# A change to a kernel

A Trainium2 kernel in raw Bass. Each change is traced through the code before it is run; then its result is given, and at the end why.

## The inputs

From the reference program:

~~~python
D_MODEL = 2048
BATCH = 1
SEQ = 256
DEPTH = 2
CHUNK = 64
N_MIXERS = 2
N_ATTN_LAYERS = (DEPTH + 1) // 2
N_SGU_LAYERS = DEPTH // 2
HEAD_DIM = 64
N_HEADS = D_MODEL // HEAD_DIM
N_KV_HEADS = 4
GROUP = N_HEADS // N_KV_HEADS
Q_WIDTH = N_HEADS * HEAD_DIM
KV_WIDTH = N_KV_HEADS * HEAD_DIM
QKV_WIDTH = Q_WIDTH + 2 * KV_WIDTH
WINDOW = 128
WINDOW_CHUNKS = WINDOW // CHUNK
BAND = WINDOW_CHUNKS * CHUNK
ROT_DIM = HEAD_DIM // 4
ROPE_THETA = 500000.0
NEG_INF = -1e30
SGU_BLOCK = 128
SGU_WIDTH = D_MODEL
SGU_GROUPS = 8
SGU_GROUP_DIM = SGU_WIDTH // SGU_GROUPS
D_FF = 4 * D_MODEL
NORM_EPS = 1e-6
POS_OFFSET_MAX = 65536
kernel_name = "hybrid_swa_sink_gmlp_trunk"
_drawn_inputs = setup_inputs
def setup_inputs(seed: int = 0) -> dict:
    key = jax.random.key(seed)
    ks = jax.random.split(key, 16)
    f32 = jnp.float32
    x = jax.random.normal(ks[0], (BATCH, SEQ, D_MODEL), f32)
    offsets = jax.random.randint(ks[1], (BATCH, 1), 0, POS_OFFSET_MAX, dtype=jnp.int32)
    positions = offsets + jnp.arange(SEQ, dtype=jnp.int32)[None, :]
    norm_gains = 1.0 + 0.05 * jax.random.normal(ks[2], (DEPTH, 4, D_MODEL), f32)
    attn_w_qkv = jax.random.normal(ks[3], (N_ATTN_LAYERS, D_MODEL, QKV_WIDTH), f32) * D_MODEL ** -0.5
    attn_w_o = jax.random.normal(ks[4], (N_ATTN_LAYERS, Q_WIDTH, D_MODEL), f32) * Q_WIDTH ** -0.5
    attn_sinks = jax.random.normal(ks[5], (N_ATTN_LAYERS, N_HEADS), f32)
    sgu_w_in = jax.random.normal(ks[6], (N_SGU_LAYERS, D_MODEL, 2 * SGU_WIDTH), f32) * D_MODEL ** -0.5
    sgu_ln_g = 1.0 + 0.05 * jax.random.normal(ks[7], (N_SGU_LAYERS, SGU_WIDTH), f32)
    sgu_ln_b = 0.02 * jax.random.normal(ks[8], (N_SGU_LAYERS, SGU_WIDTH), f32)
    sgu_w_s = jax.random.normal(ks[9], (N_SGU_LAYERS, SGU_GROUPS, SGU_BLOCK, SGU_BLOCK), f32) * SGU_BLOCK ** -0.5
    sgu_b_s = 0.1 * jax.random.normal(ks[10], (N_SGU_LAYERS, SGU_GROUPS, SGU_BLOCK), f32)
    sgu_w_out = jax.random.normal(ks[11], (N_SGU_LAYERS, SGU_WIDTH, D_MODEL), f32) * SGU_WIDTH ** -0.5
    mlp_w_up = jax.random.normal(ks[12], (DEPTH, D_MODEL, D_FF), f32) * D_MODEL ** -0.5
    mlp_w_down = jax.random.normal(ks[13], (DEPTH, D_FF, D_MODEL), f32) * D_FF ** -0.5
    return {"x": x, "positions": positions, "norm_gains": norm_gains,
            "attn_w_qkv": attn_w_qkv, "attn_w_o": attn_w_o, "attn_sinks": attn_sinks,
            "sgu_w_in": sgu_w_in, "sgu_ln_g": sgu_ln_g, "sgu_ln_b": sgu_ln_b,
            "sgu_w_s": sgu_w_s, "sgu_b_s": sgu_b_s, "sgu_w_out": sgu_w_out,
            "mlp_w_up": mlp_w_up, "mlp_w_down": mlp_w_down}
def setup_inputs(seed=0):
    import zlib
    import numpy as np
    out = dict(_drawn_inputs(seed))
    spreads = {}
    factors = {'attn_sinks': 6.809, 'sgu_ln_b': 5.769}
    for name, (base, spread) in spreads.items():
        noise = np.random.default_rng([zlib.crc32(name.encode()), seed]).standard_normal(out[name].shape)
        drawn = base * np.exp(spread * noise) if base else spread * noise
        out[name] = __import__('jax').numpy.asarray(drawn.astype(out[name].dtype))
    for name, factor in factors.items():
        out[name] = (out[name] * factor).astype(out[name].dtype)
    return out
~~~

## The kernel

This version passes the check below. Parts that the changes do not touch are left out, as marked.

~~~python
import math
from contextlib import ExitStack, contextmanager
import numpy as np
import concourse.bass as bass
from concourse import mybir
F32 = mybir.dt.float32
F32R = mybir.dt.float32r
I32 = mybir.dt.int32
ALU = mybir.AluOpType
ACT = mybir.ActivationFunctionType
AX_X = mybir.AxisListType.X
P = 128
SEQ = 256
TOK = SEQ // P
D = 2048
KB = D // P
COL = 512
NB = D // COL
SLAB_KB = 2
SLAB = SLAB_KB * COL
RAW_SLOTS = 4
SLOTS = 8
LEAD = 3
PAIRS = KB // SLAB_KB // 2
QUARTERS = 4
HEADS, HD, KVH = 32, 64, 4
GROUP = HEADS // KVH
PAIRED = GROUP // 2
CHUNK = 64
ROT = HD // 4
HALF = ROT // 2
THETA = 500000.0
SG = 8
# ... lines 34 to 40 stand in the diff
B_V = B_MLP0 + 2 * NB * QUARTERS
B_U, B_OUT = B_V + NB, B_V + 2 * NB
B_MLP1 = B_V + 3 * NB
BLOCKS = B_MLP1 + 2 * NB * QUARTERS
T_MLP0 = 2 * UNITS
T_V = T_MLP0 + 2 * NB * QUARTERS
T_U = T_V + UNITS
T_MLP1 = T_U + 2 * NB + UNITS
TWO_PI = 2 * math.pi
PI_1 = 6.28125
PI_2 = float(np.float32(math.floor((TWO_PI - PI_1) * 2.0 ** 19) / 2.0 ** 19))
PI_3 = float(np.float32(TWO_PI - PI_1 - PI_2))
ROUNDER = 1.5 * 2.0 ** 23
PI_MAX = float(np.nextafter(np.float32(math.pi), np.float32(0)))
class Chain:
    def __init__(self, eng, sem):
        self.eng, self.sem, self.n = eng, sem, 0
    def link(self, ins):
        self.n = self.n + 1
        ins.then_inc(self.sem, 1)
        self.eng.wait_ge(self.sem, self.n)
    @contextmanager
    def loop(self, start, end, links):
        before = self.n
        with self.eng.Fori(start, end) as i:
            self.n = (i - start) * links + before
            yield i
        self.n = before + (end - start) * links
def trunk(nc, x, positions, gains, w_qkv, w_o, sinks, w_in, ln_g, ln_b, w_s, b_s, w_out, w_up, w_down, out):
    ctx = ExitStack()
    with ctx:
# ... lines 72 to 79 left out
        a_hi = sb("a_hi", [P, KB, SEQ], F32R)
        a_lo = sb("a_lo", [P, KB, SEQ], F32R)
        b_hi = sb("b_hi", [P, KB, SEQ], F32R)
        b_lo = sb("b_lo", [P, KB, SEQ], F32R)
# ... lines 84 to 91 left out
        gain_cols = sb("gain_cols", [P, 8 * KB])
# ... lines 93 to 134 left out
        tb = [bank("t0"), bank("t1")]
# ... lines 136 to 154 left out
        t_hi = sem("t_hi")
        t_lo = sem("t_lo")
# ... lines 157 to 159 left out
        y_scaled = sem("y_scaled")
# ... lines 161 to 192 left out
        def at_least(eng, sem_, value):
            if not isinstance(value, int) or value > 0:
                eng.wait_ge(sem_, value)
# ... lines 196 to 205 left out
        def _(sp):
# ... lines 207 to 210 left out
            def load_block(blk, w, col, kb0=0, slabs=range(2 * PAIRS)):
                rows = w.rearrange("(k p) n -> p k n", p=P)
                for i in slabs:
                    at_least(sp, lo_made, blk * (2 * PAIRS) + (i + 1 - RAW_SLOTS))
                    src = rows[:, bass.ds(kb0 + i * SLAB_KB, SLAB_KB), bass.ds(col, COL)]
                    sp.dma_start(w_raw[:, i % RAW_SLOTS, :].rearrange("p (k n) -> p k n", k=SLAB_KB), src
                                 ).then_inc(slab_landed[i % RAW_SLOTS], 16)
            def load_mlp(base, layer):
                for q0, q1 in ((0, 1), (1, QUARTERS)):
                    with sp.Fori(q0, q1) as q:
                        with sp.Fori(0, NB) as j:
                            load_block(q * (2 * NB) + j + base, w_up[layer], q * D + j * COL)
                        with sp.Fori(0, NB) as j:
                            load_block(q * (2 * NB) + j + (base + NB), w_down[layer], j * COL, q * KB)
# ... lines 225 to 243 left out
            for n in range(UNITS):
# ... lines 245 to 248 left out
            sp.wait_ge(out_stored, 16 * UNITS)
        @block.gpsimd
        def _(pool):
# ... lines 252 to 262 left out
            pool.wait_ge(y_scaled, 2 * NB)
# ... lines 264 to 266 left out
            pool.wait_ge(y_scaled, 4 * NB)
            load_row(2, gain[:, :], ln_g[0])
            pool.dma_start(ws_raw, w_s[0].rearrange("g i j -> i g j")).then_inc(ws_landed, 16)
            pool.wait_ge(normed, 2 * NB)
            load_row(4, gain[:, :], gains[1, 1])
            pool.wait_ge(y_scaled, 6 * NB)
            load_row(5, gain[:, :], gains[1, 3])
        @block.tensor
        def _(pe):
            def multiply_slab(blk, x_hi, x_lo, i, t):
                if i == 0:
                    at_least(pe, acc_free, blk * 2 + (t - 1))
                if t == 0:
                    pe.wait_ge(lo_made, blk * (2 * PAIRS) + (i + 1))
                for k in range(SLAB_KB):
                    kb = i * SLAB_KB + k
                    tok = slice(t * P, (t + 1) * P)
                    col = slice(k * COL, (k + 1) * COL)
                    w1, w2 = w_hi[:, i % SLOTS, col], w_lo[:, i % SLOTS, col]
                    nc.tensor.matmul(acc[t][:, :], lhsT=x_hi[:, kb, tok], rhs=w1, start=(kb == 0), stop=False)
                    nc.tensor.matmul(acc[t][:, :], lhsT=x_hi[:, kb, tok], rhs=w2, start=False, stop=False)
                    last = nc.tensor.matmul(acc[t][:, :], lhsT=x_lo[:, kb, tok], rhs=w1,
                                            start=False, stop=(kb == KB - 1))
                if t == 1:
                    last.then_inc(slab_used, 1)
                elif i == 2 * PAIRS - 1:
                    last.then_inc(half_done, 1)
            def multiply(blk, x_hi, x_lo, pair, t):
                for i in (2 * pair, 2 * pair + 1):
# ... lines 296 to 302 stand in the diff
            def transpose_unit(n, use0, first_layer=False):
                pair, t = UNIT[n]
                if first_layer:
# ... lines 306 to 312 stand in the diff
                last.then_inc(t_filled, 1)
            def last_block(blk, use0=None):
                for pair in (0, 1):
                    for t in range(TOK):
                        multiply(blk, b_hi, b_lo, pair, t)
                for t in range(TOK):
                    for i in range(4, 8):
# ... lines 320 to 337 stand in the diff
                for pair in range(PAIRS):
                    for half in range(TOK):
                        multiply(blk, x_hi, x_lo, pair, half)
                        for step in (hooks or {}).get((pair, half), ()):
                            step()
            def transpose_q(g, t):
                pe.wait_ge(rotated, g + 2)
                for hp in range(PAIRED):
                    last = nc.tensor.transpose(tb[t][:, hp * P:(hp + 1) * P], s[:, t, hp * P:(hp + 1) * P],
                                               ident[:, :])
                last.then_inc(qt_filled, 1)
            def score(g, half):
                pe.wait_ge(qt_copied_dve, g + 1)
                pe.wait_ge(qt_copied_act, g + 1)
                for i in range(2):
                    c = 2 * half + i
                    nk, k0 = keys(c)
                    for e in range(2):
                        for a in range(2):
                            row = slice(e * HD, (e + 1) * HD)
                            last = nc.tensor.matmul(scores[:, e, (2 * i + a) * P:(2 * i + a) * P + nk],
                                                    lhsT=qT[row, c, 2 * a:2 * a + 2, :].rearrange("p h n -> p (h n)"),
                                                    rhs=k_cur[row, k0:k0 + nk], start=True, stop=True)
                last.then_inc(scores_made, 1)
            def transpose_p(g, half):
                pe.wait_ge(probs_made, g * 2 + (half + 1))
                for i in (1, 0):
                    nk, _ = keys(2 * half + i)
                    for m in range(PAIRED):
                        last = nc.tensor.transpose(tb[i][0:nk, m * P:(m + 1) * P],
# ... lines 368 to 385 left out
                }
                if in_o:
                    hooks[2, 1] += [lambda: transpose_p(g, 1), lambda: weigh_v(g, 1),
                                    lambda: pe.wait_ge(o_lo, 2 * KVH)]
                else:
                    hooks[3, 0] = [lambda: transpose_p(g, 1)]
                    hooks[3, 1] = [lambda: weigh_v(g, 1)]
                return hooks
            def mlp(base, layer, use0, then):
                def up_to_b(q, j, t):
                    use = q * (2 * NB) + j * 2 + (use0 + UNITS + t)
                    transpose_s(t, use, squared, q * (2 * NB) + j * 2 + (2 * NB * QUARTERS * layer + t + 1))
                def both(q, j):
                    return {(0, 0): [lambda: up_to_b(q, j, 0)], (0, 1): [lambda: up_to_b(q, j, 1)]}
                def quarter(q, blk, first, then=None, last=False):
                    if first:
                        first_block(blk, use0)
                    else:
                        plain_block(blk, a_hi, a_lo)
                    with pe.Fori(1, NB) as j:
                        plain_block(blk + j, a_hi, a_lo, both(q, j - 1))
                    down(q, blk + NB, 0, both(q, NB - 1))
                    with pe.Fori(1, NB - 1 if last else NB) as j:
                        down(q, blk + (NB + j), j, None)
                    if last:
                        last_block(blk + 2 * NB - 1, then)
# ... lines 412 to 418 stand in the diff
                                step()
                quarter(0, base, True)
                with pe.Fori(1, QUARTERS - 1) as q:
                    quarter(q, q * (2 * NB) + base, False)
                quarter(QUARTERS - 1, base + (QUARTERS - 1) * 2 * NB, False, then, True)
            pe.wait_ge(consts_made, 2)
            pe.wait_ge(gains_landed, 16)
            nc.tensor.transpose(sc[0][:, 0:P], gain_rows[:, :], ident[:, :]).then_inc(small_filled, 1)
            first_block(B_KV, 0, first_layer=True)
            def transpose_k(t):
                pe.wait_ge(rotated, 1)
                for g in range(KVH):
                    last = nc.tensor.transpose(tb[t][:, g * P:(g + 1) * P], k_sb[:, t, g * P:(g + 1) * P],
                                               ident[:, :])
                last.then_inc(kt_filled, 1)
            plain_block(B_Q, a_hi, a_lo, {(0, 0): [lambda: transpose_k(0)], (0, 1): [lambda: transpose_k(1)]})
            pe.wait_ge(kt_copied, 2)
            with pe.Fori(0, KVH - 1) as g:
                plain_block(g + (B_Q + 1), a_hi, a_lo, attend(g))
            pe.wait_ge(o_lo, 2 * (KVH - 1))
            plain_block(B_WO, b_hi, b_lo, attend(KVH - 1, in_o=True))
            with pe.Fori(1, NB - 1) as j:
                plain_block(j + B_WO, b_hi, b_lo)
            last_block(B_WO + NB - 1, UNITS)
            mlp(B_MLP0, 0, UNITS, T_V)
            first_block(B_V, T_V)
            with pe.Fori(1, NB) as j:
                plain_block(j + B_V, a_hi, a_lo)
            def transpose_ws():
                pe.wait_ge(ws_landed, 32)
                for g in range(SG):
                    last = nc.tensor.transpose(sc[g // 4][:, (g % 4) * P:(g % 4 + 1) * P], ws_raw[:, g, :],
                                               ident[:, :])
                last.then_inc(small_filled, 1)
                nc.tensor.transpose(ob[0][:, 0:SG], bs_rows[:, :], ident[0:SG, 0:SG]).then_inc(small_filled, 1)
            def gate(c):
                for t in range(TOK):
                    pe.wait_ge(normed, 2 * c + t + 1)
                    at_least(pe, gates_ready, 2 * (c - 1) + t + 1)
                    for i in range(2):
                        g = 2 * c + i
                        last = nc.tensor.matmul(sc[t][:, i * SGD:(i + 1) * SGD], lhsT=wsT[:, g, :],
                                                rhs=y[:, t, g * SGD:(g + 1) * SGD], start=True, stop=True)
                    last.then_inc(gates_made, 1)
            def first_gates():
                pe.wait_ge(small_copied, 4)
                pe.wait_ge(ws_masked, 1)
                gate(0)
            plain_block(B_U, a_hi, a_lo, {
                (0, 0): [transpose_ws], (1, 0): [first_gates], (2, 0): [lambda: gate(1)],
                (3, 0): [lambda: gate(2)], (3, 1): [lambda: gate(3)]})
            def u_to_b(j, t):
                transpose_s(t, j * 2 + (T_U + t), gated, j * 2 + (t + 1))
            with pe.Fori(1, NB) as j:
# ... lines 473 to 479 stand in the diff
            with pe.Fori(1, NB - 1) as j:
                plain_block(j + B_OUT, b_hi, b_lo)
            last_block(B_OUT + NB - 1, T_MLP1 - UNITS)
            mlp(B_MLP1, 1, T_MLP1 - UNITS, None)
        @block.scalar
        def _(act):
            def split_slabs(blk, pair):
                for i in (2 * pair, 2 * pair + 1):
                    act.wait_ge(slab_landed[i % RAW_SLOTS],
                                blk * (32 * PAIRS // RAW_SLOTS) + 16 * (i // RAW_SLOTS + 1))
                    at_least(act, slab_used, blk * (2 * PAIRS) + (i + 1 - SLOTS))
                    nc.scalar.activation(w_hi[:, i % SLOTS, :], w_raw[:, i % RAW_SLOTS, :], ACT.Copy).then_inc(hi_made, 1)
            def split_ahead(blk, pair):
                if not (isinstance(blk, int) and blk == BLOCKS - 1 and pair + LEAD >= PAIRS):
                    split_slabs(*after_pair(blk, pair))
            def split_unit(n, use0, norm):
                pair, t = UNIT[n]
# ... lines 497 to 509 stand in the diff
                nc.scalar.activation(root[:, tok], mean_sq[:, tok], ACT.Sqrt).then_inc(norm_root, 1)
            norms = [0]
            def square_h(t, part):
                f = slice(part * D // 2, (part + 1) * D // 2)
                nc.scalar.activation(b_hi[:, 8 * part + 4 * t:8 * part + 4 * t + 4, :].rearrange("p k n -> p (k n)"),
                                     h[:, t, f], ACT.Square, accum_out=pre_ssq[:, part, t:t + 1]).then_inc(norm_sum, 1)
            def first_block(blk, use0, norm, layer0=False):
                h0 = h_seen[0]
                h_seen[0] += 0 if layer0 else UNITS
                def square(t, part):
                    if layer0:
                        for c in (2 * part, 2 * part + 1):
                            act.wait_ge(x_landed[c], 16)
                    else:
                        act.wait_ge(h_ready, h0 + UNIT.index((2 * part + 1, t)) + 1)
                    square_h(t, part)
                if layer0:
                    split_unit(0, use0, norm)
                    split_slabs(0, 0)
# ... lines 529 to 550 stand in the diff
            def read_out(blk, t, dst, func):
                product_done(act, blk, t)
                return nc.scalar.activation(dst, acc[t][:, :], func, scale=r_in[:, t:t + 1])
            def square_y(blk, j, t, n):
                act.wait_ge(acc_free, blk * 2 + (t + 1))
                at_least(act, y_squared, j * TOK + (n + t))
                nc.scalar.activation(junk[:, :], y[:, t, bass.ds(j * COL, COL)], ACT.Square,
                                     accum_out=ssq[:, t, bass.ds(j, 1)]).then_inc(y_squared, 1)
            def product_to_y(base, j, n=None):
                for pair in range(PAIRS):
                    split_ahead(base + j, pair)
                if n is not None:
                    for t in range(TOK):
                        square_y(base + j, j, t, n)
            def last_block(blk, n, then=None):
                for pair in range(PAIRS - 1):
                    split_ahead(blk, pair)
                square_y(blk, NB - 1, 0, n)
# ... lines 569 to 578 stand in the diff
                    for t in range(TOK):
                        n = q * (2 * NB) + j * 2 + (sq0 + t + 1)
                        read_out(blk, t, s[:, t, :], ACT.Relu).then_inc(acc_free, 1)
                        act.wait_ge(acc_free, blk * 2 + (t + 1))
                        nc.scalar.activation(s[:, t, :], s[:, t, :], ACT.Square).then_inc(squared, 1)
                def up_splits(q, j):
                    for t in range(TOK):
                        split_s(t, q * (2 * NB) + j * 2 + (use0 + UNITS + t), j * 4)
                def quarter(q, blk, first, last):
                    if first:
                        first_block(blk, use0, 4 * layer + 2)
                    else:
                        for pair in range(PAIRS):
                            split_ahead(blk, pair)
                    if first:
                        act.wait_ge(norm_done, norms[0])
                    up_evac(q, blk, 0)
                    with act.Fori(1, NB) as j:
                        split_ahead(blk + j, 0)
                        up_splits(q, j - 1)
                        for pair in range(1, PAIRS):
                            split_ahead(blk + j, pair)
                        up_evac(q, blk + j, j)
                    split_ahead(blk + NB, 0)
                    up_splits(q, NB - 1)
                    for pair in range(1, PAIRS):
                        split_ahead(blk + NB, pair)
# ... lines 606 to 608 left out
                    if last:
                        with act.Fori(1, NB - 1) as j:
                            product_to_y(blk + NB, j, n)
                        last_block(blk + 2 * NB - 1, n, then)
# ... lines 613 to 627 left out
            nc.scalar.activation(gain_cols[:, :], sc[0][:, 0:P], ACT.Copy).then_inc(small_copied, 1)
# ... lines 629 to 631 left out
            for t in range(TOK):
                product_done(act, B_KV, t)
                once = acc[t][:, 0:256].rearrange("p (g d) -> p g d", g=KVH)
                nc.scalar.activation(k_sb[:, t, :].rearrange("p (g e d) -> p g e d", g=KVH, e=2),
                                     once.unsqueeze(2).to_broadcast([P, KVH, 2, HD]), ACT.Copy,
                                     scale=r_in[:, t:t + 1]).then_inc(qkv_evac, 1)
                nc.scalar.activation(v_band[:, 2 * t, :], acc[t][:, 256:512], ACT.Copy, scale=r_in[:, t:t + 1]
# ... lines 639 to 641 left out
            def q_evac(blk, t):
                read_out(blk, t, s[:, t, :], ACT.Copy).then_inc(acc_free, 1)
            split_ahead(B_Q, 0)
            for t in range(TOK):
                act.wait_ge(kt_filled, t + 1)
                nc.scalar.activation(kT[:, :, t * P:(t + 1) * P],
                                     tb[t][:, :].rearrange("p (g n) -> p g n", g=KVH), ACT.Copy
# ... lines 649 to 653 left out
            def copy_qT(g):
                act.wait_ge(qt_filled, g * 2 + 1)
                nc.scalar.activation(qT[:, 0:2, :, :].rearrange("p c h n -> p h c n"),
                                     tb[0][:, :].rearrange("p (h c n) -> p h c n", h=PAIRED, c=2), ACT.Copy
                                     ).then_inc(qt_copied_act, 1)
            def exponentials(g, half):
                act.wait_ge(max_made, g * 2 + (half + 1))
                for i in range(2):
                    nk, _ = keys(2 * half + i)
                    for m in range(PAIRED):
                        e, a = m // 2, m % 2
                        nc.scalar.activation(probs[:, i, m * P:m * P + nk],
                                             scores[:, e, (2 * i + a) * P:(2 * i + a) * P + nk], ACT.Exp,
                                             bias=neg_max[:, i, m:m + 1], scale=SCALE,
                                             accum_out=p_sum[:, i, m:m + 1])
                nc.scalar.activation(sink_exp[:, :, :], sink_arg[:, :, :], ACT.Exp).then_inc(exp_made, 1)
            def copy_pT(g, half):
                act.wait_ge(pt_filled, g * 2 + (half + 1))
                for i in range(2):
                    nk, _ = keys(2 * half + i)
                    last = nc.scalar.activation(pT[0:nk, i, :], tb[i][0:nk, :], ACT.Copy)
                last.then_inc(pt_copied, 1)
            def split_o(g, half):
                act.wait_ge(o_filled, g * 2 + (half + 1))
                for i in range(2):
                    c = 2 * half + i
                    last = nc.scalar.activation(b_hi[:, bass.ds(g * PAIRED, PAIRED), c * CHUNK:(c + 1) * CHUNK],
                                                ob[i][:, 0:256].rearrange("p (h n) -> p h n", h=PAIRED), ACT.Copy)
# ... lines 682 to 708 left out
            last_block(B_WO + NB - 1, 0, (UNITS, 2))
            mlp(B_MLP0, 0, UNITS, 2 * NB, (T_V, 4))
# ... lines 711 to 726 left out
            for i in range(2):
                full = sc[i][:, :].rearrange("p (g n) -> p g n", g=4)
                nc.scalar.activation(wsT[0:CHUNK, 4 * i:4 * i + 4, :], full[0:CHUNK], ACT.Copy)
                nc.scalar.activation(wsT[CHUNK:P, 4 * i:4 * i + 4, CHUNK:P], full[CHUNK:P, :, CHUNK:P],
                                     ACT.Copy).then_inc(small_copied, 1)
            act.wait_ge(small_filled, 3)
            nc.scalar.activation(bs_cols[:, :], ob[0][:, 0:SG], ACT.Copy).then_inc(small_copied, 1)
# ... lines 734 to 736 left out
            with act.Fori(1, NB) as j:
                split_ahead(j + B_U, 0)
                for t in range(TOK):
                    split_s(t, (j - 1) * 2 + (T_U + t), (j - 1) * 4)
                for pair in range(1, PAIRS):
                    split_ahead(j + B_U, pair)
                u_evac(j)
            split_ahead(B_OUT, 0)
            for t in range(TOK):
                split_s(t, 2 * (NB - 1) + T_U + t, 4 * (NB - 1))
            for pair in range(1, PAIRS):
                split_ahead(B_OUT, pair)
            for t in range(TOK):
                square_y(B_OUT, 0, t, 4 * NB)
            nc.scalar.activation(warm[:, :], ident[:, 0:1], ACT.Sqrt)
            with act.Fori(1, NB - 1) as j:
                product_to_y(B_OUT, j, 4 * NB)
            last_block(B_OUT + NB - 1, 4 * NB, (T_MLP1 - UNITS, 6))
            mlp(B_MLP1, 1, T_MLP1 - UNITS, 6 * NB, None)
        @block.vector
        def _(dve):
            chain = Chain(dve, dve_chain)
            link = chain.link
            norms, sums, squares, seen_h = [0], [0], [0], [0]
            def split_slabs(blk, pair):
                for i in (2 * pair, 2 * pair + 1):
                    dve.wait_ge(hi_made, blk * (2 * PAIRS) + (i + 1))
                    nc.vector.tensor_tensor(w_lo[:, i % SLOTS, :], w_raw[:, i % RAW_SLOTS, :],
                                            w_hi[:, i % SLOTS, :].bitcast(F32), ALU.subtract).then_inc(lo_made, 1)
            def split_ahead(blk, pair):
                if not (isinstance(blk, int) and blk == BLOCKS - 1 and pair + LEAD >= PAIRS):
# ... lines 768 to 787 stand in the diff
                nc.vector.scalar_tensor_tensor(out=h[:, t, f], in0=y[:, t, f], scalar=r_out[:, t:t + 1],
                                               in1=h[:, t, f], op0=ALU.mult, op1=ALU.add).then_inc(done, 1)
            def mean(tok=slice(0, TOK)):
                norms[0] += 1
                nc.vector.tensor_scalar(mean_sq[:, tok], sum_sq[:, tok], 1.0 / D, EPS, ALU.mult, ALU.add
                                        ).then_inc(norm_mean, 1)
            def inverse(dst, tok=slice(0, TOK)):
                dve.wait_ge(norm_root, norms[0])
                nc.vector.reciprocal(dst[:, tok], root[:, tok]).then_inc(norm_done, 1)
            def first_block(blk, use0, norm, layer0=False):
                def update(n):
                    if not layer0:
                        update_h(n)
                if layer0:
                    split_unit(0, use0, norm)
# ... lines 803 to 828 stand in the diff
                mean()
                inverse(r_in)
                split_ahead(blk, 3)
            def tile_to_y(blk, j, add, t):
                dst = y[:, t, bass.ds(j * COL, COL)]
                product_done(dve, blk, t)
                if add:
                    nc.vector.tensor_tensor(dst, acc[t][:, :], dst, ALU.add).then_inc(acc_free, 1)
                else:
                    nc.vector.tensor_copy(dst, acc[t][:, :]).then_inc(acc_free, 1)
            def to_y(blk, j, add):
                for t in range(TOK):
                    tile_to_y(blk, j, add, t)
            def scale_y(j, t, n):
                dst = y[:, t, bass.ds(j * COL, COL)]
                dve.wait_ge(y_squared, j * TOK + (n + t + 1))
                nc.vector.tensor_tensor(dst, dst, gain[:, bass.ds(j * COL, COL)], ALU.mult).then_inc(y_scaled, 1)
            def product_to_y(blk0, j, add, n=None):
                for pair in range(PAIRS):
                    split_ahead(blk0 + j, pair)
                to_y(blk0 + j, j, add)
                if n is not None:
                    for t in range(TOK):
                        scale_y(j, t, n)
            def finish_y(blk0, add, n, then=None):
                with dve.Fori(1, NB - 1) as j:
                    product_to_y(blk0, j, add, n)
                blk = blk0 + NB - 1
                for pair in range(PAIRS - 1):
                    split_ahead(blk, pair)
                for t in range(TOK):
                    tok = slice(t, t + 1)
# ... lines 861 to 882 stand in the diff
                        split_s(t, q * (2 * NB) + j * 2 + (use0 + UNITS + t), j * 4)
                def quarter(q, blk, first, last):
                    if first:
                        first_block(blk, use0, 4 * layer + 2)
                    else:
                        for pair in range(PAIRS):
                            split_ahead(blk, pair)
                    with dve.Fori(1, NB) as j:
                        split_ahead(blk + j, 0)
                        up_splits(q, j - 1)
                        for pair in range(1, PAIRS):
                            split_ahead(blk + j, pair)
                    split_ahead(blk + NB, 0)
                    up_splits(q, NB - 1)
                    for pair in range(1, PAIRS):
                        split_ahead(blk + NB, pair)
                    to_y(blk + NB, 0, not first)
                    if last:
                        for t in range(TOK):
                            scale_y(0, t, n)
                        finish_y(blk + NB, True, n, then)
                    else:
                        with dve.Fori(1, NB) as j:
                            product_to_y(blk + NB, j, not first)
                quarter(0, base, True, False)
                with dve.Fori(1, QUARTERS - 1) as q:
# ... lines 909 to 911 left out
            def rotary_angles():
# ... lines 913 to 915 left out
                for t in range(TOK):
                    last = nc.vector.tensor_scalar(ang[:, t, :], freq[:, :], pos_f[:, t:t + 1], None, ALU.mult)
                link(last)
                for i in range(2):
                    last = nc.vector.tensor_scalar(turns[:, i], ang[:, :, :], 1.0 / TWO_PI, 0.25 * i, ALU.mult, ALU.add)
                link(last)
                link(nc.vector.tensor_scalar(turns[:, :, :, :], turns[:, :, :, :], ROUNDER, None, ALU.add))
                link(nc.vector.tensor_scalar(turns[:, :, :, :], turns[:, :, :, :], ROUNDER, None, ALU.subtract))
                for n, part in enumerate((PI_1, PI_2, PI_3)):
                    for i in range(2):
                        last = nc.vector.scalar_tensor_tensor(
                            out=red[:, i], in0=turns[:, i], scalar=-part, in1=ang[:, :, :] if n == 0 else red[:, i],
                            op0=ALU.mult, op1=ALU.add)
# ... lines 929 to 933 left out
                link(nc.vector.tensor_scalar(neg_sink[:, :, :, :], sink_rows[:, :, :].rearrange("p (g a) e -> p g e a", a=2),
                                             -1.0, None, ALU.mult))
            dve.wait_ge(small_copied, 1)
            first_block(B_KV, 0, 0, layer0=True)
            def rotate(x, heads):
# ... lines 939 to 941 left out
                nc.vector.tensor_tensor(part[0], t1, cos, ALU.mult)
                nc.vector.tensor_tensor(part[1], t2, sin, ALU.mult)
                nc.vector.tensor_tensor(part[2], t2, cos, ALU.mult)
                link(nc.vector.tensor_tensor(part[3], t1, sin, ALU.mult))
                nc.vector.tensor_tensor(t1, part[0], part[1], ALU.subtract)
# ... lines 947 to 963 left out
            def copy_qT(g):
                dve.wait_ge(qt_filled, g * 2 + 2)
                nc.vector.tensor_copy(qT[:, 2:4, :, :].rearrange("p c h n -> p h c n"),
                                      tb[1][:, :].rearrange("p (h c n) -> p h c n", h=PAIRED, c=2)
                                      ).then_inc(qt_copied_dve, 1)
            def row_max(g, half):
# ... lines 970 to 976 left out
                link(nc.vector.scalar_tensor_tensor(out=neg_max[:, :, :], in0=mx[:, :, :], scalar=-SCALE,
                                                    in1=sink, op0=ALU.mult, op1=ALU.min))
                nc.vector.tensor_tensor(sink_arg[:, :, :], neg_max[:, :, :], sink, ALU.subtract
                                        ).then_inc(max_made, 1)
            def normalise(g, half):
# ... lines 982 to 984 left out
                for i in range(2):
                    nk, _ = keys(2 * half + i)
                    p = probs[:, i, :].rearrange("p (m n) -> p m n", m=PAIRED)[:, :, 0:nk]
                    last = nc.vector.tensor_tensor(p, p, r_den[:, i, :].unsqueeze(2).to_broadcast([P, PAIRED, nk]),
                                                   ALU.mult)
                last.then_inc(probs_made, 1)
            def split_o(g, half):
                dve.wait_ge(o_hi, g * 2 + (half + 1))
                for i in range(2):
                    c = 2 * half + i
                    at = (slice(None), bass.ds(g * PAIRED, PAIRED), slice(c * CHUNK, (c + 1) * CHUNK))
                    last = nc.vector.tensor_tensor(b_lo[at], ob[i][:, 0:256].rearrange("p (h n) -> p h n", h=PAIRED),
                                                   b_hi[at].bitcast(F32), ALU.subtract)
# ... lines 998 to 1023 left out
            for t in range(TOK):
                scale_y(0, t, 0)
            finish_y(B_WO, False, 0, (UNITS, 2))
            mlp(B_MLP0, 0, UNITS, 2 * NB, (T_V, 4))
# ... lines 1028 to 1050 left out
            def layer_norm(c):
                f = slice(c * COL, (c + 1) * COL)
                for t in range(TOK):
                    last = nc.vector.tensor_scalar(y[:, t, f], y[:, t, f], moments[:, t, 0:1], r_out[:, t:t + 1],
                                                   ALU.subtract, ALU.mult)
                link(last)
                for t in range(TOK):
                    last = nc.vector.tensor_tensor(y[:, t, f], y[:, t, f], gain[:, f], ALU.mult)
# ... lines 1059 to 1069 left out
            def apply_gates(j):
                for t in range(TOK):
                    dve.wait_ge(acc_free, j * 2 + (2 * B_U + t + 1))
                    nc.vector.tensor_tensor(s[:, t, :], s[:, t, :], y[:, t, bass.ds(j * COL, COL)], ALU.mult
# ... lines 1074 to 1082 left out
            with dve.Fori(1, NB) as j:
                split_ahead(j + B_U, 0)
                for t in range(TOK):
                    split_s(t, (j - 1) * 2 + (T_U + t), (j - 1) * 4)
# ... lines 1087 to 1090 left out
            for t in range(TOK):
                split_s(t, 2 * (NB - 1) + T_U + t, 4 * (NB - 1))
# ... lines 1093 to 1096 left out
            for t in range(TOK):
                scale_y(0, t, 4 * NB)
            finish_y(B_OUT, False, 4 * NB, (T_MLP1 - UNITS, 6))
            mlp(B_MLP1, 1, T_MLP1 - UNITS, 6 * NB, None)
# ... lines 1101 to 1115 left out
~~~

## The check

Each version is built for the chip and then run in the instruction-level simulator with its race detector on. The run must end, and the outputs must be finite and agree with the reference within bounds. A version can fail by a data race, a semaphore race, a deadlock, NaN or inf, wrong values, a read of memory that it has not written, or a refusal by the build. The simulator fills memory that was never written with NaN and refuses most reads of bytes that still belong to an earlier tile. The race detector takes semaphore waits and drains, with what follows from them, as order. Queue order serves between TensorE's matmuls and transposes, except in the row-tile case below; on another engine it does not order a compute instruction's write after an earlier compute instruction's read, whatever the distance. It also counts as data races, when nothing orders them, two engines on one PSUM bank and 32-partition quadrant, reads included; two matmuls from different row tiles of one tiling mode into one bank and quadrant; and two Pool instructions in which different Q7 cores both read or both write the same 16 partitions, the cores being counted from each operand's start partition. A wait on an engine's compute instruction covers its earlier compute instructions. Most reads of SBUF or PSUM bytes last written under another tensor's name are refused, padding included.

## Change 1, to the kernel above

~~~diff
--- before.py
+++ after.py
@@ -34,7 +34,7 @@
 SGD = D // SG
 EPS = 1e-6
 SCALE = 1.0 / math.sqrt(HD)
-UNIT = [(0, 0), (1, 0), (0, 1), (1, 1), (2, 0), (2, 1), (3, 0), (3, 1)]
+UNIT = [(0, 0), (1, 0), (2, 0), (0, 1), (1, 1), (2, 1), (3, 0), (3, 1)]
 UNITS = len(UNIT)
 B_KV, B_Q, B_WO = 0, 1, 5
 B_MLP0 = B_WO + NB
@@ -296,7 +296,7 @@
                     multiply_slab(blk, x_hi, x_lo, i, t)
             def transpose_s(t, use, ready, count):
                 pe.wait_ge(ready, count)
-                at_least(pe, t_lo, use - 1)
+                at_least(pe, t_lo, (use - 1) * 4)
                 for k in range(4):
                     last = nc.tensor.transpose(tb[t][:, k * P:(k + 1) * P], s[:, t, k * P:(k + 1) * P], ident[:, :])
                 last.then_inc(t_filled, 1)
@@ -306,7 +306,7 @@
                     pe.wait_ge(x_landed[pair], 16)
                 else:
                     pe.wait_ge(h_ready, h_base[0] + n + 1)
-                at_least(pe, t_lo, use0 + n - 1)
+                at_least(pe, t_lo, (use0 + n - 1) * 4)
                 for k in range(4):
                     f = (4 * pair + k) * P
                     last = nc.tensor.transpose(tb[n % 2][:, k * P:(k + 1) * P], h[:, t, f:f + P], ident[:, :])
@@ -320,18 +320,19 @@
                         if t == 1 and i == 7 and use0 is not None:
                             transpose_unit(0, use0)
                         multiply_slab(blk, b_hi, b_lo, i, t)
+                if use0 is not None:
+                    transpose_unit(1, use0)
             def first_block(blk, use0, first_layer=False):
+                order = [(t, i) for t in range(TOK) for i in range(6)] + [(t, i) for t in range(TOK) for i in (6, 7)]
+                units = {0: [2], 2: [3], 4: [4], 6: [5], 8: [6], 10: [7]}
                 if first_layer:
                     transpose_unit(0, use0, True)
-                order = [(t, i) for t in range(TOK) for i in range(4)]
-                order += [(t, i) for pair in (2, 3) for t in range(TOK) for i in (2 * pair, 2 * pair + 1)]
-                units = {0: 1, 2: 2, 4: 3, 6: 4, 8: 5, 10: 6, 12: 7}
+                    units = {0: [1], 2: [2], 3: [3], 4: [4], 6: [5], 8: [6], 10: [7]}
                 for step, (t, i) in enumerate(order):
-                    if i % 2 == 0:
-                        pe.wait_ge(t_lo, use0 + UNIT.index((i // 2, t)) + 1)
+                    pe.wait_ge(t_lo, (use0 + UNIT.index((i // 2, t))) * 4 + (i % 2 + 1) * SLAB_KB)
                     multiply_slab(blk, a_hi, a_lo, i, t)
-                    if step in units:
-                        transpose_unit(units[step], use0, first_layer)
+                    for n in units.get(step, ()):
+                        transpose_unit(n, use0, first_layer)
                 h_base[0] += 0 if first_layer else UNITS
             h_base = [0]
             def plain_block(blk, x_hi, x_lo, hooks=None):
@@ -412,7 +413,7 @@
                 def down(q, blk, j, hooks):
                     for pair in range(PAIRS):
                         if hooks and pair == PAIRS - 1:
-                            pe.wait_ge(t_lo, q * (2 * NB) + (use0 + UNITS + 2 * NB))
+                            pe.wait_ge(t_lo, q * (8 * NB) + 4 * (use0 + UNITS + 2 * NB))
                         for half in range(TOK):
                             multiply(blk, b_hi, b_lo, pair, half)
                             for step in (hooks or {}).get((pair, half), ()):
@@ -473,7 +474,7 @@
                 plain_block(j + B_U, a_hi, a_lo, {(0, 0): [lambda: u_to_b(j - 1, 0)],
                                                   (0, 1): [lambda: u_to_b(j - 1, 1)]})
             def gated_ready():
-                pe.wait_ge(t_lo, T_U + 2 * NB)
+                pe.wait_ge(t_lo, 4 * (T_U + 2 * NB))
             plain_block(B_OUT, b_hi, b_lo, {(0, 0): [lambda: u_to_b(NB - 1, 0)],
                                             (0, 1): [lambda: u_to_b(NB - 1, 1)],
                                             (2, 1): [gated_ready]})
@@ -497,13 +498,12 @@
                 act.wait_ge(t_filled, use0 + n + 1)
                 for k in range(4):
                     kb = 4 * pair + k
-                    last = nc.scalar.activation(a_hi[:, kb, t * P:(t + 1) * P], tb[n % 2][:, k * P:(k + 1) * P],
-                                                ACT.Copy, scale=gain_cols[:, norm * KB + kb:norm * KB + kb + 1])
-                last.then_inc(t_hi, 1)
+                    nc.scalar.activation(a_hi[:, kb, t * P:(t + 1) * P], tb[n % 2][:, k * P:(k + 1) * P], ACT.Copy,
+                                         scale=gain_cols[:, norm * KB + kb:norm * KB + kb + 1]).then_inc(t_hi, 1)
             def split_s(t, use, kb0):
                 act.wait_ge(t_filled, use + 1)
                 nc.scalar.activation(b_hi[:, bass.ds(kb0, 4), t * P:(t + 1) * P],
-                                     tb[t][:, :].rearrange("p (k n) -> p k n", k=4), ACT.Copy).then_inc(t_hi, 1)
+                                     tb[t][:, :].rearrange("p (k n) -> p k n", k=4), ACT.Copy).then_inc(t_hi, 4)
             def take_root(tok=slice(0, TOK)):
                 norms[0] += 1
                 act.wait_ge(norm_mean, norms[0])
@@ -529,22 +529,22 @@
                     split_unit(1, use0, norm)
                     split_slabs(0, 1)
                 split_unit(2, use0, norm)
-                split_unit(3, use0, norm)
                 if layer0:
                     split_slabs(0, 2)
                 else:
                     split_ahead(blk - 1, 3)
-                split_ahead(blk, 0)
+                split_unit(3, use0, norm)
                 split_unit(4, use0, norm)
                 square(0, 0)
+                split_unit(5, use0, norm)
+                split_ahead(blk, 0)
+                split_unit(6, use0, norm)
+                split_unit(7, use0, norm)
                 split_ahead(blk, 1)
-                split_unit(5, use0, norm)
                 square(1, 0)
-                split_unit(6, use0, norm)
+                square(0, 1)
+                square(1, 1)
                 split_ahead(blk, 2)
-                square(0, 1)
-                split_unit(7, use0, norm)
-                square(1, 1)
                 take_root()
                 split_ahead(blk, 3)
             h_seen = [0]
@@ -569,10 +569,9 @@
                 take_root(slice(0, 1))
                 if then:
                     split_unit(0, *then)
+                    split_unit(1, *then)
                 square_y(blk, NB - 1, 1, n)
                 take_root(slice(1, 2))
-                if then:
-                    split_unit(1, *then)
             def mlp(base, layer, use0, n, then):
                 sq0 = 2 * NB * QUARTERS * layer
                 def up_evac(q, blk, j):
@@ -768,20 +767,19 @@
                     split_slabs(*after_pair(blk, pair))
             def split_unit(n, use0, norm):
                 pair, t = UNIT[n]
-                dve.wait_ge(t_hi, use0 + n + 1)
                 for k in range(4):
                     kb = 4 * pair + k
+                    dve.wait_ge(t_hi, (use0 + n) * 4 + k + 1)
                     tok = slice(t * P, (t + 1) * P)
-                    last = nc.vector.scalar_tensor_tensor(
+                    nc.vector.scalar_tensor_tensor(
                         out=a_lo[:, kb, tok], in0=tb[n % 2][:, k * P:(k + 1) * P],
                         scalar=gain_cols[:, norm * KB + kb:norm * KB + kb + 1],
-                        in1=a_hi[:, kb, tok].bitcast(F32), op0=ALU.mult, op1=ALU.subtract)
-                last.then_inc(t_lo, 1)
+                        in1=a_hi[:, kb, tok].bitcast(F32), op0=ALU.mult, op1=ALU.subtract).then_inc(t_lo, 1)
             def split_s(t, use, kb0):
-                dve.wait_ge(t_hi, use + 1)
+                dve.wait_ge(t_hi, (use + 1) * 4)
                 at = (slice(None), bass.ds(kb0, 4), slice(t * P, (t + 1) * P))
                 nc.vector.tensor_tensor(b_lo[at], tb[t][:, :].rearrange("p (k n) -> p k n", k=4),
-                                        b_hi[at].bitcast(F32), ALU.subtract).then_inc(t_lo, 1)
+                                        b_hi[at].bitcast(F32), ALU.subtract).then_inc(t_lo, 4)
             def update_h(n, done=h_ready):
                 pair, t = UNIT[n]
                 f = slice(pair * COL, (pair + 1) * COL)
@@ -803,26 +801,25 @@
                     split_slabs(0, 0)
                     split_unit(1, use0, norm)
                     split_slabs(0, 1)
-                update(3)
                 split_unit(2, use0, norm)
-                split_unit(3, use0, norm)
                 if layer0:
                     split_slabs(0, 2)
                 else:
                     split_ahead(blk - 1, 3)
+                update(4)
+                split_unit(3, use0, norm)
+                update(5)
+                split_unit(4, use0, norm)
+                update(6)
+                split_unit(5, use0, norm)
                 split_ahead(blk, 0)
-                update(4)
-                split_unit(4, use0, norm)
-                update(5)
-                split_ahead(blk, 1)
-                split_unit(5, use0, norm)
-                update(6)
                 update(7)
                 split_unit(6, use0, norm)
-                split_ahead(blk, 2)
                 split_unit(7, use0, norm)
+                split_ahead(blk, 1)
                 if layer0:
                     rotary_angles()
+                split_ahead(blk, 2)
                 sums[0] += 2 * TOK
                 dve.wait_ge(norm_sum, sums[0])
                 link(nc.vector.tensor_tensor(sum_sq[:, :], pre_ssq[:, 0, :], pre_ssq[:, 1, :], ALU.add))
@@ -861,22 +858,27 @@
                     if t == 1 and then:
                         split_unit(0, *then)
                     tile_to_y(blk, NB - 1, add, t)
+                    if t == 1 and then:
+                        split_unit(1, *then)
                     dve.wait_ge(y_squared, n + 2 * (NB - 1) + t + 1)
                     link(nc.vector.tensor_reduce(sum_sq[:, tok], ssq[:, t, :], AX_X, ALU.add))
                     mean(tok)
-                    scale_y(NB - 1, t, n)
+                    if not then or t == 1:
+                        scale_y(NB - 1, t, n)
                     inverse(r_out, tok)
                     dve.wait_ge(norm_done, norms[0])
-                    dve.wait_ge(y_scaled, n + 2 * (NB - 1) + t + 1)
                     if not then:
+                        dve.wait_ge(y_scaled, n + 2 * (NB - 1) + t + 1)
                         for pair in range(PAIRS):
                             update_h(UNIT.index((pair, t)), out_ready)
                     elif t == 0:
-                        update_h(0)
-                        update_h(1)
+                        dve.wait_ge(y_scaled, n + 2 * (NB - 1))
+                        for unit in (0, 1, 2):
+                            update_h(unit)
+                        scale_y(NB - 1, t, n)
                     else:
-                        update_h(2)
-                        split_unit(1, *then)
+                        dve.wait_ge(y_scaled, n + 2 * NB)
+                        update_h(3)
             def mlp(base, layer, use0, n, then):
                 def up_splits(q, j):
                     for t in range(TOK):
~~~

### Trace

1. The diff, hunk by hunk.
 - `UNIT` reordered: pairs 0, 1, 2 of t=0, then of t=1, then (3,0), (3,1).
 - PE `transpose_s`, `transpose_unit`: the `t_lo` wait is multiplied by 4 (banks `tb[0]`, `tb[1]`).
 - PE `last_block` now transposes unit 1 at its end. `first_block` runs slabs 0..5 per t, then 6 and 7, with waits on `t_lo` inside a unit.
 - `down`, `gated_ready`: `t_lo` thresholds times 4.
 - ACT `split_unit`: `then_inc(t_hi, 1)` on each of four activations. `split_s` increments by 4.
 - ACT `first_block`, `last_block`: order of splits, squares (`b_hi` as scratch) and roots.
 - DVE `split_unit`: waits `t_hi` and increments `t_lo` for each k. `split_s` by 4.
 - DVE `first_block`, `finish_y`: order of `update_h`, `split_unit`, `scale_y` and slab splits.

2. Counting of `t_lo` and `t_hi`. Each unit adds 4 in ones, and each `split_s` adds 4. A use u ends at 4(u+1). For `transpose_unit(n)` the wait is (use0+n-1)*4, which is the end of use use0+n-2, the last one in the same bank. With use0=8, n=2 it is 36, the end of use 8 (unit 0). `down` for q=1 in MLP0 waits 32+4*(8+8+8)=128, against the old 8+24=32 times 4. `gated_ready` scales likewise. The last count is 4*104=416, below the 680 that `slab_used` reaches in the passing kernel. These counts agree.

3. Is an increment of 4 legal on a compute instruction? The Trainium skill's overview says compute semaphores step by 1, stated beside the DMA rule of 16. No printed line of the builder shows a refusal of 4. This stays a small risk of a build error, not a finding.

4. PE `first_block`, not first layer. Step 0 is (t0, slab 0), which needs kb 0 and 1, and waits 4*use0+2. Step 1 waits 4*use0+4. Step 4 needs unit 2, transposed after step 0. Step 6 (t1, slab 0) needs unit 3, transposed after step 2. Step 8 needs unit 4 (after step 4), step 10 unit 5 (after 6), step 12 unit 6 (after 8), and step 14 unit 7 (after 10). In the first layer unit 1 follows step 0 and is needed at step 2, and unit 3 follows step 3. Every need comes after its transpose.

5. Do the weight slabs still flow? PE consumes slabs 0..5 of t=0 before any `slab_used` of the block. Slabs 4 and 5 of the block come from `split_ahead(blk - 1, 3)`, which needs `slab_used` (blk-1)*8+6, met by `last_block`. Slabs 6 and 7 need blk*8 at most. `split_ahead(blk, 1)` needs blk*8+2, reached at step 7, which needs unit 3, already split above it on both engines. `split_ahead(blk, 3)` needs blk*8+6, at step 11, which needs unit 5. No cycle appears.

6. Handover at the end of a layer. Could it deadlock? DVE at t=0 runs `tile_to_y`, mean, inverse, then updates 0, 1, 2, so `h_ready` reaches 3. PE transposes unit 0 before slab 7 of t=1 and unit 1 after it. ACT takes root 0, then splits units 0 and 1, then waits for `acc_free` blk*2+2. DVE splits unit 0, runs `tile_to_y` for t=1, and splits unit 1. Each wait has its producer earlier on its own or another queue. ACT's `take_root(slice(1, 2))` follows with DVE's second mean. It advances.

7. Are the inputs of `update_h` ready? Units 0..2 read `y` columns of j=0..2 at t=0, and the wait is `y_scaled` n+6, which is all of j=0..2. `scale_y(3, 0)` follows, and t=1 waits n+8 before `update_h(3)`. Units 4..7 come afterwards. The gain reload on Pool still waits for 2*NB, so it cannot overtake the later `scale_y`.

8. ACT's squares. `square(0, 0)` waits index((1,0))+1=2, covering (0,0) and (1,0). `square(1, 0)` waits 5, `square(0, 1)` 7 and `square(1, 1)` 8, each with both of its pairs inside. They overwrite `b_hi`, which `last_block` reads, but `split_unit(4)` stands first and its `t_filled` follows all those matmuls. Closed by that wait.

9. The split inside one unit. Both engines read the transposed unit from PSUM: ACT reads `tb[n % 2][:, k * P:(k + 1) * P]` into `a_hi`, and DVE reads the same slice as `in0`. Four slices of 128 fp32 are 2 KiB, so all four k of a unit lie in one bank, over all 128 partitions and all four quadrants.
 - Previously DVE waited `use0 + n + 1`, with the only increment on the last activation. ACT had therefore left the bank before DVE read it.
 - Now DVE waits `(use0 + n) * 4 + k + 1`. For unit 0 of layer 0, use0=0: at k=0 DVE passes at `t_hi`=1, after the first activation only. It reads bank `t0`, columns 0..127.
 - ACT has no wait between k=0 and k=1. Its second activation reads bank `t0`, columns 128..255.

10. Does anything order ACT's k=1 read and DVE's k=0 read? ACT's only wait in the unit is `act.wait_ge(t_filled, use0 + n + 1)`, before k=0. DVE's `t_lo` increment is awaited only by PE. DVE's k=0 does not wait for `t_hi`=2. Neither access precedes the other by any semaphore. The same holds for k=2 and k=3 of every unit, and a middle unit, n=4 with use0=8, passes at `t_hi`=49 while activations 50..52 are still reading bank `t0`.

11. Do disjoint columns or pure reads excuse it? The Trainium skill's PSUM page says that ScalarE and VectorE on the same bank and quadrant collide even when both read and the columns are disjoint. The check counts reads too. The overlap is reached at the first unit of the first block.

12. `split_s` is unaffected, since one activation does the whole tile and DVE waits (use+1)*4. Across units, ACT's unit n+1 uses the other bank, and PE returns to a bank only after all four `t_lo` increments. The fault is confined to `split_unit`.

13. Weighing. Arithmetic, slab flow, handover and squares hold on the printed lines. The increment of 4 is a remote build risk. The missing order between ACT and DVE on one PSUM bank holds on every schedule from unit 0 on, so the forecast is a data race, reported as a PSUM bank conflict.

Verdict before the run: it fails with a data race (chance of passing: 4 in 100).

### Result

The version failed with a data race.

~~~text
PsumBankConflict: PSUM bank conflict (core 0): DVE READ(t0) and the earlier Activation READ(t0) both use PSUM bank 2, partitions 0-31, and nothing orders them: the earlier instruction is Activation instruction #9 and engine DVE is only synchronized with Activation instructions through #6.
Prior Instruction I-6757 : ACT Activation out=[dt.float32r@a_hi_set+768:[[4096, 128], [1, 128]]] in=[dt.float32@t0_set+384:[[512, 128], [1, 128]], 0, dt.float32@gain_cols_set+3:[[128, 128], [1, 1]], 0] func=ActivationFunctionType.Copy  update:S[t_hi]++1
Current Instruction I-9448 : DVE TensorScalarPtr wait:S[t_hi]>=1 out=[dt.float32r@a_lo_set:[[4096, 128], [1, 128]]] in=[dt.float32@t0_set:[[512, 128], [1, 128]], dt.float32@gain_cols_set:[[128, 128], [1, 1]], dt.float32@a_hi_set:[[4096, 128], [1, 128]]] op0=AluOpType.mult reverse0=False op1=AluOpType.subtract reverse1=False apply_transpose=False is_tensor_scalar_addr=False is_scalar_tensor_tensor=True is_tensor_tensor_scan=False negate_second_output=False  update:S[t_lo]++1
~~~

## Trying a fix

Step 10 found this. The message's DVE read is k=0 in `t0`, passed by `S[t_hi]>=1`; Activation #9 is k=3, at `t0_set+384`, while DVE is synchronized only through #6, k=0. DVE must wait for all four increments before its first bank read.

~~~diff
--- before.py
+++ after.py
@@ -768,7 +768,7 @@
             def split_unit(n, use0, norm):
                 pair, t = UNIT[n]
+                dve.wait_ge(t_hi, (use0 + n + 1) * 4)
                 for k in range(4):
                     kb = 4 * pair + k
-                    dve.wait_ge(t_hi, (use0 + n) * 4 + k + 1)
                     tok = slice(t * P, (t + 1) * P)
                     nc.vector.scalar_tensor_tensor(
~~~

The wait of `(use0 + n + 1) * 4` puts all four ACT reads of the bank before DVE's first. ACT needs nothing from DVE inside a unit, so no cycle arises, and DVE still adds one to `t_lo` per slice, so PE can start mid-unit. Counts stay as recounted. What remains is a fault in the new handover or block order that the early stop hid; its waits trace through. Chance of passing: 85 in 100.

The patched version passed the check.

The run confirms that one wait for all four copies clears the conflict, and that the new order and the increments of 4 pass the check; the patched version was not run on a chip. The patch cures the fault. It gives up DVE's overlap with ACT inside a unit, which one bank does not allow, and keeps the per-slice `t_lo` increments that let PE start mid-unit. `split_s` needed no mending.

## Why change 1 failed

The deciding rule is in the check: two engines on one PSUM bank and quadrant, when nothing orders them, count as a race, reads included. The four slices of a unit share one bank. Before the change `last.then_inc(t_hi, 1)` stood on ACT's last copy alone, so DVE's wait ahead of its loop covered every ACT read of the unit.

The Trainium skill's PSUM page gives the measurement: a ScalarE read with a VectorE read in one bank and quadrant raises an error, and colliding reads mostly return wrong data. A chip would be harmed wherever the reads overlap; this kernel was not run there.

The trace in hindsight. The forecast was right, and steps 9 to 11 decided it. Step 10 worked the pair of DVE's k=0 and ACT's k=1; the message names ACT's k=3, which "The same holds for k=2 and k=3" covers if read as ACT's copies. DVE's own k=3 read did wait for all four. Recounted and right: 36, 128, 416, 680, 49 and the square waits 2, 5, 7, 8. The doubt of step 3 is settled: the build accepted increments of 4, and the patched version keeps them on `t_hi` and `t_lo`. It also keeps the new order of steps 4 to 8, which passed with it. Step 5 rested on the left-out `after_pair`, step 6 on the left-out `product_done`.

To carry over. When a per-tile semaphore between two engines is split into per-slice increments, check whether the slices share a PSUM bank and quadrant. If they do, every access of one engine there must be ordered against every access of the other, even when both only read disjoint columns. Making the consumer wait for the producer's last access to that bank is one way to do it.
